# A change to a kernel

A Trainium2 kernel in Tile. Each change is traced through the code before it is run; then its result is given, and at the end why.

## The inputs

From the reference program:

~~~python
D_MODEL = 1024
BATCH = 1
SEQ = 256
DEPTH = 2
MIX_WIDTH = D_MODEL
ATTN_WIDTH = MIX_WIDTH // 2
HGRN_WIDTH = MIX_WIDTH - ATTN_WIDTH
HEAD_DIM = 64
N_ATTN_HEADS = ATTN_WIDTH // HEAD_DIM
HGRN_EXPAND = 64
N_HGRN_HEADS = HGRN_WIDTH // HGRN_EXPAND
HGRN_VDIM = HGRN_WIDTH // N_HGRN_HEADS
DILATED_PATTERNS = ((128, 1), (512, 4), (2048, 16))
ATTN_BLOCK = 128
HGRN_CHUNK = 64
ROPE_THETA = 10000.0
N_EXPERTS = 16
N_GROUPS = 4
EXPERTS_PER_GROUP = N_EXPERTS // N_GROUPS
TOP_K = 2
D_FF_EXPERT = 512
RMS_EPS = 1e-6
IN_COLS = 3 * ATTN_WIDTH + 4 * HGRN_WIDTH
kernel_name = 'hybrid_dilated_attn_hgrn2_grouped_moe_adaln'
_drawn_inputs = setup_inputs
def setup_inputs(seed: int = 0) -> dict:
    key = jax.random.key(seed)
    ks = jax.random.split(key, 16)
    D, E, F = D_MODEL, N_EXPERTS, D_FF_EXPERT
    offsets = jax.random.randint(ks[2], (BATCH, 1), 0, 1024, dtype=jnp.int32)
    positions = (offsets + jnp.arange(SEQ, dtype=jnp.int32)[None, :]).astype(jnp.int32)
    return {
        'x': jax.random.normal(ks[0], (BATCH, SEQ, D), jnp.float32),
        'c': jax.random.normal(ks[1], (BATCH, D), jnp.float32),
        'positions': positions,
        'w_in': jax.random.normal(ks[3], (DEPTH, D, IN_COLS), jnp.float32) * D ** -0.5,
        'w_out': jax.random.normal(ks[4], (DEPTH, MIX_WIDTH, D), jnp.float32) * MIX_WIDTH ** -0.5,
        'attn_norm': 1.0 + 0.05 * jax.random.normal(ks[5], (DEPTH, ATTN_WIDTH), jnp.float32),
        'hgrn_norm': 1.0 + 0.05 * jax.random.normal(ks[6], (DEPTH, HGRN_WIDTH), jnp.float32),
        'lb_params': 0.5 * jax.random.normal(ks[7], (DEPTH, HGRN_WIDTH), jnp.float32),
        'ada_w': jax.random.normal(ks[8], (DEPTH, D, 6 * D), jnp.float32) * (0.5 * D ** -0.5),
        'ada_b': 0.02 * jax.random.normal(ks[9], (DEPTH, 6 * D), jnp.float32),
        'w_router': jax.random.normal(ks[10], (D, E), jnp.float32) * D ** -0.5,
        'b_router': 0.01 * jax.random.normal(ks[11], (E,), jnp.float32),
        'w_gate': jax.random.normal(ks[12], (DEPTH, E, D, F), jnp.float32) * D ** -0.5,
        'w_up': jax.random.normal(ks[13], (DEPTH, E, D, F), jnp.float32) * D ** -0.5,
        'w_down': jax.random.normal(ks[14], (DEPTH, E, F, D), jnp.float32) * F ** -0.5,
        'final_norm': 1.0 + 0.05 * jax.random.normal(ks[15], (D,), jnp.float32),
    }
def setup_inputs(seed=0):
    import zlib
    import numpy as np
    out = dict(_drawn_inputs(seed))
    spreads = {}
    factors = {'hgrn_norm': 2.862, 'lb_params': 4.71}
    for name, (base, spread) in spreads.items():
        noise = np.random.default_rng([zlib.crc32(name.encode()), seed]).standard_normal(out[name].shape)
        drawn = base * np.exp(spread * noise) if base else spread * noise
        out[name] = __import__('jax').numpy.asarray(drawn.astype(out[name].dtype))
    for name, factor in factors.items():
        out[name] = (out[name] * factor).astype(out[name].dtype)
    return out
~~~

## The kernel

This version passes the check below. Parts that the changes do not touch are left out, as marked.

~~~python
from contextlib import ExitStack, nullcontext
import concourse.bass as bass
import concourse.tile as tile
from concourse import mybir
from concourse._compat import with_exitstack
from concourse.bass_isa import ReduceOp
F32 = mybir.dt.float32
I32 = mybir.dt.int32
F32R = mybir.dt.float32r
AF = mybir.ActivationFunctionType
ALU = mybir.AluOpType
AX = mybir.AxisListType
P = 128
D = 1024
S = 256
L = 2
NE = 16
FF = 512
EPS = 1e-6
BIG = 1000.0
SHARES = ((96, 32), (96, 32), (96, 32), (64, 64), (64, 64), (64, 64))
NF = 4
NV = NE - NF
GF = NF // 2
MIX_SLOTS = 8
MOE_EXTRA = 7
SPLIT_BUFS = 4
TWO_PI = 6.283185307179586
C_ID = 0
C_ONE = 128
C_INVF = 256
C_INC = 288
C_EARLY = 292
C_BIAS = 292
C_U = 676
C_IOTA = 804
C_LM = 1060
C_LO = 1508
C_LIM = 1524
C_KEY = 1540
C_NUM = 1556
C_CAP = 1572
C_POW = 1588
C_N = 1604
class Ring:
    def __init__(self, tc, pool, nslots):
        self.nc = tc.nc
        self.free = []
        self.extra = set()
        self.bound = 0
        self.gate = 0
        self.specs = []
        self.issued = []
        self.n_issued = 0
        self.count = 0
        self.add(pool, nslots)
    def add(self, pool, n, extra=False):
        for _ in range(n):
            self.lend(pool, f"w{self.count}", extra)
            self.count += 1
    def lend(self, pool, tag, extra=True):
        self.free.append((pool, tag))
        if extra:
            self.extra.add((pool, tag))
    def pump(self):
        while self.n_issued < len(self.specs):
            keys = [k for k in self.free if self.n_issued < self.bound or k not in self.extra]
            if not keys or self.n_issued >= self.gate:
                break
            key = keys[0]
            self.free.remove(key)
            pool, tag = key
            label, width, src = self.specs[self.n_issued]
            t = pool.tile([P, 2048], F32, tag=tag, name=f"{tag}_{self.n_issued}")
            v = t.rearrange("p (a b) -> p a b", b=width)
            self.nc.sync.dma_start(v, src() if callable(src) else src)
            self.issued.append((key, label, v))
            self.n_issued += 1
    def drop_extra(self):
        assert all(k in self.free for k in self.extra)
        self.free = [k for k in self.free if k not in self.extra]
        self.extra = set()
    def take(self, label):
        for i, (key, lab, v) in enumerate(self.issued):
            if lab == label:
                del self.issued[i]
                return key, v
        raise KeyError(label)
    def release(self, key):
        self.free.append(key)
        self.pump()
HF, HQ, AQ, AK, AV, HI, HG = 4, 3, 0, 1, 2, 5, 6
@with_exitstack
def tile_trunk(ctx: ExitStack, tc: tile.TileContext, x, c, positions, w_in, w_out, attn_norm,
# ... lines 95 to 97 left out
    pe, ve, ac, gp = nc.tensor, nc.vector, nc.scalar, nc.gpsimd
    cp = ctx.enter_context(tc.tile_pool(name="cp", bufs=1))
    mp = ctx.enter_context(tc.tile_pool(name="mp", bufs=1))
    wp = ctx.enter_context(tc.tile_pool(name="wp", bufs=1))
    pp = ctx.enter_context(tc.tile_pool(name="pp", bufs=2, space=bass.MemoryType.PSUM))
    ps_n = [0]
    def psum(tag):
        ps_n[0] += 1
        return pp.tile([P, 512], F32, tag=tag, name=f"{tag}_{ps_n[0]}")
    ring = Ring(tc, wp, MIX_SLOTS)
    lp = ctx.enter_context(tc.tile_pool(name="lp", bufs=1))
    def spec8(label, src):
        v = src.rearrange("(p j) f -> p j f", j=8)
        return [(label + (h,), 512, v[:, 4 * h:4 * h + 4, :]) for h in range(2)]
    def spec4(label, src, perm):
        v = src.rearrange(perm, p=P)
        return [(label + (h,), 1024, v[:, 2 * h:2 * h + 2, :]) for h in range(2)]
    def add_ada(l, b):
        ring.specs += spec8(("ada", l, b), ada_w[l, :, b * 512:(b + 1) * 512])
    ORDER = (HF, HQ, AQ, AK, AV, HI, HG)
    ADA_AFTER = {HF: (4,), HQ: (), AQ: (5,), AK: (6,), AV: (7,), HI: (8,), HG: (9,)}
    ROUTES = (("pe",) * 6, ("pe","pe","pe","pe","ve","ve"))
    COL_AFTER = {HF: (), HQ: (), AQ: (0,), AK: (1,), AV: (2,), HI: (3,), HG: ()}
    expert = {}
    def expert_spec(nm, w, l, g, i, h):
        def src():
            if g < GF:
                v = w[l, 2 * g + i]
            else:
                v = w[l, bass.ds(expert[l](g, i), 1)].rearrange("o a b -> (o a) b")
            if nm == "d":
                return v.rearrange("(p j) d -> p j d", j=4)[:, :, 512 * h:512 * h + 512]
            return v.rearrange("(p j) f -> p j f", j=8)[:, 4 * h:4 * h + 4, :]
        return ((nm, l, g, i, h), 512, src)
# ... lines 132 to 155 left out
    cs = cp.tile([P, C_N], F32, name="cs")
    X = cp.tile([P, 2, D], F32, name="X")
    cT = cp.tile([P, 8], F32, name="cT")
    brow = cp.tile([P, 512], F32, name="brow")
    posi = cp.tile([P, 2], I32, name="posi")
    wr = cp.tile([P, 8, NE], F32, name="wr")
    br = cp.tile([P, NE], F32, name="br")
    prow = cp.tile([32, P], F32, name="prow")
    pcol = cp.tile([P, 24], F32, name="pcol")
# ... lines 165 to 167 left out
    ring.gate = 2
# ... lines 169 to 171 left out
    ring.gate = 4
# ... lines 173 to 178 left out
    ring.gate = 8
# ... lines 180 to 184 left out
    ring.gate = gates[0]
    lbp = pcol[:, 0:8].rearrange("p (l g) -> p l g", l=L)
    gains = pcol[:, 8:24].rearrange("p (k l g) -> p k l g", k=2, l=L)
    ident = cs[:, C_ID:C_ID + 128]
    abias = cs[:, C_BIAS:C_BIAS + 384]
    umat = cs[:, C_U:C_U + 128]
    ones = cs[:, C_ONE:C_ONE + 128]
# ... lines 192 to 202 left out
    mhalf = cp.tile([P, 4], F32, name="mhalf")
    gp.memset(mhalf, -0.5)
    cact = cp.tile([P, 8], F32, name="cact")
    cz = cp.tile([P, 8, 32], F32, name="cz")
    gp.memset(cz, 0.0)
    ac.activation(cact, cT, AF.Sigmoid)
    ve.tensor_tensor(cact, cact, cT, op=ALU.mult)
    ve.tensor_copy(cz[:, :, 0], cact)
    lb = cp.tile([P, L, 4], F32, name="lb")
    oml = cp.tile([P, L, 4], F32, name="oml")
    def lower_bounds():
# ... lines 214 to 216 left out
        tmp4 = cp.tile([P, 4], F32, name="tmp4")
        mx4 = cp.tile([P, 4], F32, name="mx4")
# ... lines 219 to 230 left out
    cosf = cp.tile([P, 2, 64], F32, name="cosf")
    sinf = cp.tile([P, 2, 64], F32, name="sinf")
    def rope_tables():
        posf = cp.tile([P, 2], F32, name="posf")
        ang = cp.tile([P, 2, 32], F32, name="ang")
        kk = cp.tile([P, 2, 32], F32, name="kk")
        ve.tensor_copy(posf, posi)
        for tt in range(2):
# ... lines 239 to 241 left out
        ve.tensor_scalar(kk, kk, magic, None, op0=ALU.subtract)
# ... lines 243 to 247 left out
        ac.activation(kk, ang, AF.Sin, scale=0.5)
        ve.tensor_tensor(kk, kk, kk, op=ALU.mult)
# ... lines 250 to 252 left out
    mcol = cp.tile([P, 4, 8], F32, name="mcol")
    modB = {}
    ssum = cp.tile([P, 4], F32, name="ssum")
    rstd = cp.tile([P, 4], F32, name="rstd")
    def rsqrt_of(dst, src, n):
        gp.tensor_scalar(dst, src, 1.0 / n, EPS, op0=ALU.mult, op1=ALU.add)
        return gp.tensor_tensor(dst, dst, mhalf[:, :dst.shape[1]], op=ALU.pow)
    def ada_rows(l, b, tag):
        ps = psum(tag)
        for r in range(2):
            key, w = ring.take(("ada", l, b, r))
            for t in range(4):
                pe.matmul(ps[32 * t:32 * t + 32, :], cz[:, r * 4 + t, :], w[:, t, :], start=(r == 0), stop=(r == 1),
                          tile_position=(0, 32 * t))
            ring.release(key)
        acc = mp.tile([P, 512], F32, tag="acc", name=f"acc{l}_{b}")
        k = l * 12 + b
        ve.scalar_tensor_tensor(acc, brow, ident[:, k:k + 1], ps, op0=ALU.mult, op1=ALU.add)
        return acc
    def ada_init(l, b, tag, eng):
        acc = mp.tile([P, 512], F32, tag=tag, name=f"{tag}{l}_{b}")
        k = l * 12 + b
        eng.tensor_scalar(acc, brow, ident[:, k:k + 1], None, op0=ALU.mult)
        return acc
    def ada_rows_ve(l, b, out):
        acc = ada_init(l, b, "accn", ve)
        for r in range(2):
            key, w = ring.take(("ada", l, b, r))
            for t in range(4):
                j = r * 4 + t
                ve.scalar_tensor_tensor(acc, w[:, t, :], cact[:, j:j + 1], acc, op0=ALU.mult, op1=ALU.add)
                if t == 3:
                    ring.release(key)
                yield
        out.append(acc)
    def ada_rows_ap(l, b, out):
        acc = ada_init(l, b, "acc", gp)
        for r in range(2):
            key, w = ring.take(("ada", l, b, r))
            for t in range(4):
                j = r * 4 + t
                ac.activation(w[:, t, :], w[:, t, :], AF.Copy, scale=cact[:, j:j + 1])
                gp.tensor_tensor(acc, acc, w[:, t, :], op=ALU.add)
                if t == 3:
                    ring.release(key)
                yield
        out.append(acc)
    def ada_col(b, acc, tag):
        pst = psum(tag)
        w, half = {0: 0, 1: 1, 3: 2, 4: 3}[b // 2], b % 2
        av = acc.rearrange("k (m e) -> k m e", e=8)
        hs = slice(64 * half, 64 * half + 64)
        for j in range(8):
            pe.matmul(pst[hs, j:j + 1], av[:, :, j], ones[:, 0:1], start=True, stop=True,
                      tile_position=(0, 64 * half))
        ve.tensor_copy(mcol[hs, w, :], pst[hs, 0:8])
    def ada_cols(l):
        prev = None
        for b in range(4):
            acc = ada_rows(l, b, "at")
            if prev is not None:
                ada_col(*prev, "mm")
            prev = (b, acc)
        ada_col(*prev, "mm")
    def ada_block(l, b, route, spread):
        w, half = b // 2 - 2, b % 2
        if half == 0:
            if w == 1:
                pair = mp.tile([P, 2, D], F32, tag="mod12", name=f"mod12_{l}")
                modB[1], modB[2] = pair[:, 0, :], pair[:, 1, :]
            elif w != 2:
                modB[w] = mp.tile([P, D], F32, tag="mod0", name=f"mod{w}_{l}")
        if route == "pe":
            acc = ada_rows(l, b, "at")
            yield
        else:
            box = []
            yield from (ada_rows_ap if route == "ap" else ada_rows_ve)(l, b, box)
            acc = box[0]
        dst = modB[w][:, half * 512:(half + 1) * 512]
        if spread == "pe":
            ps = psum("at")
            pe.matmul(ps, ones, acc, start=True, stop=True)
            ac.activation(dst, ps, AF.Copy)
        else:
            gp.partition_all_reduce(dst, acc, P, ReduceOp.add)
        if w in (1, 2):
            ada_col(b, acc, "at")
        yield
    nrm = cp.tile([P, 2], F32, name="nrm")
    nsum = cp.tile([P, 2, 2], F32, name="nsum")
    def square_half(tt, hf):
        junk = mp.tile([P, 512], F32, tag="acc", name="junk")
        ac.activation(junk, X[:, tt, hf * 512:(hf + 1) * 512], AF.Square, accum_out=nsum[:, tt, hf:hf + 1])
    def norm_scale():
        ve.tensor_reduce(nrm, nsum, axis=AX.X, op=ALU.add)
        return rsqrt_of(nrm, nrm, D)
    def norm_all():
        for tt in range(2):
            for hf in range(2):
                square_half(tt, hf)
        return norm_scale()
    def rms_stat(junk, tt):
        ac.activation(junk, X[:, tt, :], AF.Square, accum_out=ssum[:, tt:tt + 1])
        rsqrt_of(rstd[:, tt:tt + 1], ssum[:, tt:tt + 1], D)
    halves = ((0, 64, 0), (64, 128, 1))
    def mixing(l, sp, carry, scaled):
        xh = mp.tile([P, 2, D], F32, tag="h", name=f"xh{l}")
        pss = [psum(t) for t in ("tr", "tr", "hg", "hg")]
        for tt in range(2):
# ... lines 363 to 370 left out
        F = sp.tile([P, 4, S], F32, tag="F", name="F")
        K = sp.tile([P, 4, S], F32, tag="K", name="K")
        Q = sp.tile([P, 4, 2, S], F32, tag="Q", name="Q")
        VG = mp.tile([P, 2048], F32, tag="h", name=f"VG{l}")
        Vh = VG[:, 0:1024].rearrange("p (t e) -> p t e", t=2)
        G = VG[:, 1024:2048].rearrange("p (g t) -> p g t", g=4)
        V = sp.tile([P, 2, 512], F32, tag="V", name="V")
        QT = sp.tile([P, 4, 2, S], F32, tag="QT", name="QT")
        KT = sp.tile([P, 4, S], F32, tag="KT", name="KT")
        ST0 = sp.tile([P, 8, S], F32, tag="ST0", name="ST0")
        ST1 = sp.tile([P, 8, P], F32, tag="ST1", name="ST1")
# ... lines 382 to 390 left out
        held = {}
        n_split = [0]
        def split_next():
# ... lines 394 to 397 left out
            lab, j, c0, last = pieces[i]
            if lab not in held:
                held[lab] = ring.take(lab)
            key, wt = held[lab]
            src = wt[:, j, c0:c0 + 512]
            hi = lp.tile([P, 512], F32R, tag="whi", bufs=SPLIT_BUFS, name="whi")
            lo = lp.tile([P, 512], F32R, tag="wlo", bufs=SPLIT_BUFS, name="wlo")
            ac.activation(hi, src, AF.Copy)
            (gp if i % 3 == 2 and 3 < i < 56 else ve).tensor_tensor(lo, src, hi.bitcast(F32), op=ALU.subtract)
            splits.append((hi, lo))
            if last:
                ring.release(key)
        def next_split(ahead=True):
            if not splits:
                split_next()
            r = splits.pop(0)
            if ahead:
                split_next()
            return r
        for _ in range(SPLIT_BUFS - 1):
            split_next()
        hH = lp.tile([P, 8, S], F32R, tag="hH", name="hH")
        hL = lp.tile([P, 8, S], F32R, tag="hL", name="hL")
        for j in range(8):
            ps = pss[j // 2][:, (j % 2) * 256:(j % 2) * 256 + 256]
            sc_, sh_ = mcol[:, 1, j:j + 1], mcol[:, 0, j:j + 1]
            t_ = lp.tile([P, S], F32, tag="rt1", bufs=2, name="t32")
            ac.activation(hH[:, j, :], ps, AF.Identity, scale=sc_, bias=sh_)
            ve.scalar_tensor_tensor(t_, ps, sc_, hH[:, j, :].bitcast(F32), op0=ALU.mult, op1=ALU.subtract)
            ve.tensor_scalar(hL[:, j, :], t_, sh_, None, op0=ALU.add)
        def mm3(ps, aH, aL, bH, bL, first, last):
            pe.matmul(ps, aH, bH, start=first, stop=False)
            pe.matmul(ps, aH, bL, start=False, stop=False)
            pe.matmul(ps, aL, bH, start=False, stop=last)
        def chan_major():
            pss = [psum("mm"), psum("mm")]
            for j in range(8):
                hi, lo = next_split()
                for cg in range(4):
                    cc = slice(cg * 128, (cg + 1) * 128)
                    o = pss[cg // 2][:, (cg % 2) * 256:(cg % 2) * 256 + 256]
                    mm3(o, hi[:, cc], lo[:, cc], hH[:, j, :], hL[:, j, :], j == 0 and cg % 2 == 0, j == 7 and cg % 2 == 1)
                if j < 7:
                    yield None
            yield [ps.rearrange("p (i t) -> p i t", i=2) for ps in pss]
        def tok_major():
            pss = [psum("mm"), psum("mm")]
            for j in range(8):
                hi, lo = next_split()
                for tt in range(2):
                    tk = slice(tt * 128, (tt + 1) * 128)
                    mm3(pss[tt], hH[:, j, tk], hL[:, j, tk], hi, lo, j == 0, j == 7)
                if j < 7:
                    yield None
            yield pss
        def rotary_store(pss, which):
            raws = []
            for tt in range(2):
                t1 = lp.tile([P, 8, 64], F32, tag="rt1", bufs=2, name="rt1")
                ac.activation(t1, pss[tt].rearrange("p (h e) -> p h e", e=64), AF.Copy)
                raws.append(t1)
            for tt in range(2):
                t1 = raws[tt]
                t2 = sp.tile([P, 8, 64], F32, tag="rt2", bufs=2, name="rt2")
# ... lines 462 to 512 left out
        def rotaries():
            for which in range(2):
                while len(state.get("rot", ())) <= which:
                    yield
                for _ in state["rot"][which]:
                    yield
            state["qk"] = True
        def hgrn_scores():
# ... lines 521 to 536 left out
            for lv in range(7):
                h = 1 << lv
                nb = 64 // h
                ntot = sp.tile([P, 4, S // (2 * h)], F32, tag=f"tot{lv}", name=f"tot{lv}") if lv < 6 else None
# ... lines 541 to 574 left out
        AT = sp.tile([P, 4, S], F32, tag="AT", name="AT")
        rng = ((0, 128), (128, 384))
        def attention():
# ... lines 578 to 581 left out
            def finish(hh, sc, po):
                cg, hd = hh // 2, hh % 2
                pt = psum("tr")
                for i in range(3):
                    pe.transpose(pt[:, i * 128:(i + 1) * 128], sc[:, i * 128:(i + 1) * 128], ident)
                et = sp.tile([P, 384], F32, tag="et", bufs=2, name="et")
                ac.activation(et, pt[:, 0:384], AF.Copy)
                yield
                hs = slice(cg * 128 + hd * 64, cg * 128 + hd * 64 + 64)
                o = po[hd * 64:hd * 64 + 64, 0:256]
                pe.matmul(o, V[:, 0, hs], et[:, 0:256], start=True, stop=False, tile_position=(0, hd * 64))
                pe.matmul(o[:, 128:256], V[:, 1, hs], et[:, 256:384], start=False, stop=True,
                          tile_position=(0, hd * 64))
                if hd == 1:
                    ac.activation(AT[:, cg, :], po[:, 0:256], AF.Copy)
            for hh in range(9):
                if hh < 8:
# ... lines 599 to 602 left out
                    sc = sp.tile([P, 384], F32, tag="sc", bufs=2, name="sc")
                    mx = sp.tile([P, 2], F32, tag="mx", bufs=2, name="mx")
                    dn = sp.tile([P, 2], F32, tag="dn", bufs=2, name="dn")
# ... lines 606 to 625 left out
        def stats(sq, k):
            st = psum("tr")
            for tt in range(2):
                for cg in range(4):
                    pe.matmul(st[:, tt:tt + 1], sq[:, cg, tt * 128:(tt + 1) * 128], ones[:, 0:1], start=(cg == 0),
                              stop=(cg == 3))
            ve.tensor_copy(ssum[:, k:k + 2], st[:, 0:2])
            rsqrt_of(rstd[:, k:k + 2], ssum[:, k:k + 2], 512)
        def hgrn_out():
            while "vh" not in state or "tree" not in state:
                yield
            M32 = state["M32"] = sp.tile([P, 4, S], F32, tag="Q", name="M32")
            sqR = sp.tile([P, 4, S], F32, tag="K", name="sqR")
# ... lines 639 to 651 left out
        def ada_rest():
            for i, b in enumerate(ORDER):
                for a in ADA_AFTER[b]:
                    while n_split[0] < 8 * i + 8:
                        yield
                    yield from ada_block(l, a, ROUTES[l][a - 4], "gp")
        def ada_next():
            for i, b in enumerate(ORDER):
                for a in COL_AFTER[b]:
                    while n_split[0] < 8 * i + 8:
                        yield
                    box = []
                    yield from ada_rows_ve(l + 1, a, box)
                    ada_col(a, box[0], "at")
                    yield
        def run(gens):
            gens = list(gens)
            while gens:
                gens = [g for g in gens if next(g, gens) is not gens]
# ... lines 671 to 674 left out
        for i, _ in enumerate(inproj()):
# ... lines 676 to 678 left out
                next(gens[2], None)
            next(ada, None)
        run(gens)
        tiny = sp.tile([P, 1], F32, tag="mx", bufs=2, name="tiny")
        with tc.issue_after(state["exp"].ins):
            ac.activation(tiny, ones[:, 0:1], AF.Sigmoid)
            for cgp, ps in enumerate(state["G"]):
                sig = ac.activation(G[:, 2 * cgp:2 * cgp + 2, :], ps, AF.Sigmoid)
        MH = lp.tile([P, 8, S], F32R, tag="hH", name="MH")
        ML = lp.tile([P, 8, S], F32R, tag="hL", name="ML")
# ... lines 689 to 692 left out
        sqA = sp.tile([P, 4, S], F32, tag="F", name="sqA")
# ... lines 694 to 696 left out
        for c in range(0, 4, 2):
            cc = slice(4 + c, 6 + c)
            ve.tensor_tensor(M32[:, c:c + 2, :], M32[:, c:c + 2, :], G[:, c:c + 2, :], op=ALU.mult)
            ac.activation(MH[:, cc, :], M32[:, c:c + 2, :], AF.Copy)
            ve.tensor_tensor(ML[:, cc, :], M32[:, c:c + 2, :], MH[:, cc, :].bitcast(F32), op=ALU.subtract)
        stats(sqA, 0)
        run([ada])
        carry.update(MH=MH, ML=ML, mm3=mm3, next_split=next_split)
    def out_proj(l, MH, ML, mm3, next_split):
        def add_x(ps, tt, hf, k, eng):
            ds_ = slice(hf * 512, (hf + 1) * 512)
            u = lp.tile([P, 512], F32, tag="rt1", bufs=2, name="u")
            ve.scalar_tensor_tensor(u, ps, rstd[:, k:k + 1], modB[0][:, ds_], op0=ALU.mult, op1=ALU.mult)
            eng.tensor_tensor(X[:, tt, ds_], X[:, tt, ds_], u, op=ALU.add)
        pss = [psum(t) for t in ("mm", "mm", "at", "at")]
        for cg in range(4):
            for hf in range(2):
                hi, lo = next_split()
                for tt in range(2):
                    tk = slice(tt * 128, (tt + 1) * 128)
                    mm3(pss[tt * 2 + hf], MH[:, cg, tk], ML[:, cg, tk], hi, lo, cg == 0, cg == 3)
        for tt in range(2):
            for hf in range(2):
                add_x(pss[tt * 2 + hf], tt, hf, tt, gp)
        for hf in range(2):
            ws = [next_split(False) for cg in range(4)]
            pss = [psum("mm") for tt in range(2)]
            for tt in range(2):
                tk = slice(tt * 128, (tt + 1) * 128)
                for cg, (hi, lo) in enumerate(ws):
                    mm3(pss[tt], MH[:, 4 + cg, tk], ML[:, 4 + cg, tk], hi, lo, cg == 0, cg == 3)
                add_x(pss[tt], tt, hf, 2 + tt, ve)
    def router_weights(sp):
        wrs = sp.tile([P, 8, NE], F32, tag="wrs", name="wrs")
        wrt = sp.tile([P, 8, NE], F32, tag="wrt", name="wrt")
        lcon = sp.tile([P, NE], F32, tag="lcon", name="lcon")
        ve.tensor_tensor(wrs, wr, mcol[:, 3, :, None].to_broadcast([P, 8, NE]), op=ALU.mult)
        ve.tensor_tensor(wrt, wr, mcol[:, 2, :, None].to_broadcast([P, 8, NE]), op=ALU.mult)
        ve.tensor_reduce(lcon, wrt.rearrange("p j e -> p e j"), axis=AX.X, op=ALU.add)
        ps = psum("tr")
        pe.matmul(ps[:, 0:NE], ones, lcon, start=True, stop=True)
        ve.tensor_tensor(lcon, ps[:, 0:NE], br, op=ALU.add)
        return wrs, lcon
    def norm2(l, xT, wrs):
        h2 = mp.tile([P, 2, D], F32, tag="h", name=f"h2{l}")
        lg = psum("hg")
        for tt in range(2):
            tk = slice(tt * 128, (tt + 1) * 128)
            for jq in range(2):
                ps = psum("tr")
                for i in range(4):
                    pe.transpose(ps[:, i * 128:(i + 1) * 128], X[:, tt, 4 * jq + i::8], ident)
                (ac.copy if jq else ve.tensor_copy)(xT[:, 4 * jq:4 * jq + 4, tk], ps.rearrange("p (i t) -> p i t", i=4))
            for j in range(8):
                done = pe.matmul(lg[:, tt * NE:(tt + 1) * NE], xT[:, j, tk], wrs[:, j, :], start=(j == 0), stop=(j == 7))
            rms_stat(h2[:, tt, :], tt)
        for tt in range(2):
            ve.scalar_tensor_tensor(h2[:, tt, :], X[:, tt, :], rstd[:, tt:tt + 1], modB[2], op0=ALU.mult,
                                    op1=ALU.mult)
            gp.tensor_tensor(h2[:, tt, :], h2[:, tt, :], modB[1], op=ALU.add)
        return h2, lg, done
    def router(lg, lcon, sp):
        def t(shape, name):
            return sp.tile([P] + shape, F32, tag=name, name=name)
        e = t([8, 4], "e")
        ef = e.rearrange("p (t g) i -> p t (g i)", t=2)
        m2 = t([2, 1], "m2")
        for tt in range(2):
            ve.scalar_tensor_tensor(ef[:, tt, :], lg[:, tt * NE:(tt + 1) * NE], rstd[:, tt:tt + 1], lcon, op0=ALU.mult,
                                    op1=ALU.add)
        ve.tensor_reduce(m2[:, :, 0], ef, axis=AX.X, op=ALU.max)
        ve.tensor_tensor(ef, ef, m2.to_broadcast([P, 2, 16]), op=ALU.subtract)
        ac.activation(e, e, AF.Exp)
        ve.tensor_reduce(m2[:, :, 0], ef, axis=AX.X, op=ALU.add)
        ve.reciprocal(m2, m2)
        ve.tensor_tensor(ef, ef, m2.to_broadcast([P, 2, 16]), op=ALU.mult)
        def ahead(v, n, nm, limit):
            a4, b4 = t([n, 4, 4], nm + "a"), t([n, 4, 4], nm + "b")
            r = t([n, 4], nm + "r")
            vj = v[:, :, None, :].to_broadcast([P, n, 4, 4])
            vi = v[:, :, :, None].to_broadcast([P, n, 4, 4])
            ve.tensor_tensor(a4, vj, vi, op=ALU.is_ge)
            ve.tensor_tensor(a4, a4, lo4[:, None].to_broadcast([P, n, 4, 4]), op=ALU.mult)
            ve.tensor_tensor(b4, a4, a4.rearrange("p n i j -> p n j i"), op=ALU.subtract)
            ve.tensor_reduce(r, b4, axis=AX.X, op=ALU.add)
            ve.tensor_tensor(r, r, limit[:, None, :].to_broadcast([P, n, 4]), op=ALU.is_lt)
            return r
        cw = t([8, 4], "cw")
        sel = ahead(e, 8, "q", lim2)
        ve.tensor_tensor(cw, e, sel, op=ALU.mult)
        gs = t([8], "gs")
        ve.tensor_reduce(gs, cw, axis=AX.X, op=ALU.add)
        gsel = ahead(gs.rearrange("p (t g) -> p t g", t=2), 2, "g", lim1).rearrange("p t g -> p (t g)")[:, :, None]
        ve.tensor_tensor(sel, sel, gsel.to_broadcast([P, 8, 4]), op=ALU.mult)
        rk = t([2, 16], "rk")
# ... lines 792 to 798 left out
        ve.tensor_tensor(gr, gr, gsel, op=ALU.mult)
        ve.tensor_tensor(cw, cw, gr.to_broadcast([P, 8, 4]), op=ALU.mult)
        ve.scalar_tensor_tensor(rk, sf, -BIG, pk[:, 0:32].rearrange("p (t e) -> p t e", t=2), op0=ALU.mult,
                                op1=ALU.add)
        cwf = cw.rearrange("p (t g) i -> p t (g i)", t=2)
        def order():
# ... lines 805 to 824 left out
            idi = sp.tile([P, n], I32, tag="idi", name="idi")
# ... lines 826 to 833 left out
        def excess(cnt, oh):
# ... lines 835 to 838 left out
            codei = sp.tile([P, 2], I32, tag="codei", name="codei")
# ... lines 840 to 844 left out
            ve.scalar_tensor_tensor(bits[:, 1, :], cap, 128.0, cnt, op0=ALU.add, op1=ALU.is_lt)
            ve.tensor_tensor(bits, bits, pow2[:, None, :].to_broadcast([P, 2, 16]), op=ALU.mult)
            ve.tensor_reduce(codef, bits, axis=AX.X, op=ALU.add)
            ve.tensor_copy(codei, codef)
            return cap, codei
        return rk, cwf, order, excess
    def moe(l, sp, h2, lg, lcon, done):
        hH = lp.tile([P, 2, D], F32R, tag="hH", name="h2H")
        hL = lp.tile([P, 2, D], F32R, tag="hL", name="h2L")
        rk, cw, order, excess = router(lg, lcon, sp)
        def one_hot(dst, cols, parts, base=0):
            for tt in range(2):
                for (a, b), col in zip(parts, cols):
                    ve.tensor_scalar(dst[:, tt, a:b], iota[:, base:base + b - a], col[:, tt:tt + 1], None,
                                     op0=ALU.is_equal)
        def wide(n, cols, name):
            return [lp.tile([P, 512 // cols, cols], F32, tag="whi", bufs=SPLIT_BUFS, name=name) for _ in range(n)]
        def work(shape, dt, name):
            return lp.tile([P] + shape, dt, tag="wlo", bufs=SPLIT_BUFS, name=name)
        def gather_one(Pm):
            hg = wide(2, P, "hg")
            for jb in range(2):
                ps = psum("tr")
                for jj in range(4):
                    for tt in range(2):
                        pe.matmul(ps[:, jj * 128:(jj + 1) * 128], h2[:, tt, jb * 4 + jj::8], Pm[:, tt, :].bitcast(F32),
                                  start=(tt == 0), stop=(tt == 1))
                (ac.copy if jb else ve.tensor_copy)(hg[jb], ps.rearrange("p (j s) -> p j s", j=4))
            return [hg[j // 4][:, j % 4, :] for j in range(8)]
# ... lines 874 to 886 left out
        def slots(Pm, wcols, parts):
            Pf = Pm.bitcast(F32)
            sc = lp.tile([P, S], F32R, tag="rt1", bufs=2, name="scat")
            cws = sp.tile([P, 1], F32, tag="cws", bufs=2, name="cws")
# ... lines 891 to 900 left out
        def tiles(parts):
            r = []
            for i, (a, b) in enumerate(parts):
                while a < b:
                    n = next(n for n in (128, 64, 32) if a % n == 0 and a + n <= b)
                    r.append((i, a, n))
                    a += n
            return r
        def mm_tiles(ps, lhs, ws, ts_, first, last):
            for i, a, n in ts_:
                pe.matmul(ps[a:a + n, :], lhs[:, a:a + n], ws[i], start=first, stop=last,
                          tile_position=(0, a) if n < 128 else None)
        def proj(ps, hg, w, ts_):
            for j in range(8):
                mm_tiles(ps, hg[j], [w[j // 4][i][:, j % 4, :] for i in range(len(w[0]))], ts_, j == 0, j == 7)
        def gate(hg, wg, ts_):
            pg = psum("mm")
            proj(pg, hg, wg, ts_)
            a = work([FF], F32, "a")
            ac.activation(a, pg, AF.Silu)
            return a
        def up(hg, wu, a, ts_, fill=None):
            pu = psum("mm")
            proj(pu, hg, wu, ts_)
            ve.tensor_tensor(a, a, pu, op=ALU.mult)
            if fill:
                fill()
            pt = psum("tr")
            for jj in range(4):
                pe.transpose(pt[:, jj * 128:(jj + 1) * 128], a[:, jj::4], ident)
            aT = work([4, P], F32, "aT")
            ac.activation(aT, pt.rearrange("p (j s) -> p j s", j=4), AF.Copy)
            return aT
        def down(aT, wd, ts_, hf):
            ps = psum("hg")
            for jj in range(4):
                mm_tiles(ps, aT[:, jj, :], [w[:, jj, :] for w in wd[hf]], ts_, jj == 0, jj == 3)
            return ps
        def weigh(yy, ps, cws, hf):
            u = mp.tile([P, 512], F32, tag="accn", name="u")
            ve.scalar_tensor_tensor(u, ps, cws, modB[3][:, hf * 512:(hf + 1) * 512], op0=ALU.mult, op1=ALU.mult)
            ac.activation(yy[:, 0, :], u, AF.Copy)
            ve.tensor_tensor(yy[:, 1, :], u, yy[:, 0, :].bitcast(F32), op=ALU.subtract)
        def scatter(yy, sc, hf, tt):
            ds_ = slice(hf * 512, (hf + 1) * 512)
            ps = psum("at")
            for i in range(2):
                pe.matmul(ps, sc[:, tt * 128:(tt + 1) * 128], yy[:, i, :], start=(i == 0), stop=(i == 1))
            ve.tensor_tensor(X[:, tt, ds_], X[:, tt, ds_], ps, op=ALU.add)
        def take4(nm, g):
            r = [[ring.take((nm, l, g, i, h)) for i in range(2)] for h in range(2)]
            return [k for row in r for k, _ in row], [[v for _, v in row] for row in r]
# ... lines 953 to 962 left out
        def number(g, i):
            k = NV - 1 - (g - GF) if i else g - GF
            if k not in loaded:
                loaded[k] = nc.sync.value_load(idi[0:1, k:k + 1], min_val=NF, max_val=15)
            return loaded[k]
        expert[l] = number
        ring.gate = gates[l + 1] if l + 1 < L else len(ring.specs)
        ring.pump()
        for q, (n, _) in enumerate(SHARES):
            cols[q + GF] = ([rp[:, :, k] for k in (q, NV - 1 - q)], [wp_[:, :, k] for k in (q, NV - 1 - q)],
                            ((0, n), (n, 128)))
        for tt in range(2):
            ac.activation(hH[:, tt, :], h2[:, tt, :], AF.Copy)
            gp.tensor_tensor(hL[:, tt, :], h2[:, tt, :], hH[:, tt, :].bitcast(F32), op=ALU.subtract)
        with tc.issue_after(marks[0].ins), tc.issue_after(marks[1].ins):
            for b in (10, 11):
                for _ in ada_block(l, b, "pe", "pe"):
                    pass
        sl = {0: slots(Pm0, cols[0][1], even)}
        cap, codei = excess(cnt, oh)
        prev = None
        for g in range(8):
# ... lines 985 to 990 left out
            aT = up(hgs.pop(g), wu, a0, ts_, prev)
            for k in ku:
                ring.release(k)
            if g == 0:
                Pm = work([2, P], F32R, "Pm1")
                one_hot(Pm, cols[1][0], cols[1][2])
                hgs[1] = gather_one(Pm)
# ... lines 998 to 1007 left out
            yy = mp.tile([P, 2, 2, 512], F32R, tag="h", name="yy")
            sc, cws = sl.pop(g)
            for hf in range(2):
                weigh(yy[:, hf], down(aT, wd, ts_, hf), cws, hf)
                for k in kd[2 * hf:2 * hf + 2]:
                    ring.release(k)
            def fin(yy, sc, last=False):
                for hf in range(2):
                    for tt in range(2):
                        scatter(yy[:, hf], sc, hf, tt)
                        if last:
                            square_half(tt, hf)
            prev = (lambda yy, sc: lambda last=False: fin(yy, sc, last))(yy, sc)
        prev(True)
        scaled = norm_scale()
        code = [nc.values_load(codei[0:1, i:i + 1], min_val=0, max_val=65535) for i in range(2)]
        whole = ((0, 128),)
        with tc.If(code[0] > 0):
            ve.tensor_tensor(rk, rk, cap[:, None, :].to_broadcast([P, 2, 16]), op=ALU.subtract)
            for e in range(NE):
                with tc.If(((code[0] >> e) & 1) > 0):
                    ws = {}
                    for nm, w in (("g", w_gate), ("u", w_up), ("d", w_down)):
# ... lines 1031 to 1033 left out
                        for h in range(2):
                            t_ = sp.tile([P, 2048], F32, tag=ring_tags[len(ws) * 2 - 2 + h], name="wx")
# ... lines 1036 to 1039 left out
                    def more(p):
                        Px = work([2, P], F32R, "Px")
                        one_hot(Px, [rk[:, :, e]], whole, p * 128)
                        hg = wide(2, P, "hgx")
                        for jb in range(2):
                            ps = psum("tr")
                            for jj in range(4):
                                o = ps[:, jj * 128:(jj + 1) * 128]
                                for tt in range(2):
                                    pe.matmul(o, hH[:, tt, jb * 4 + jj::8], Px[:, tt, :], start=(tt == 0), stop=False)
                                    pe.matmul(o, hL[:, tt, jb * 4 + jj::8], Px[:, tt, :], start=False, stop=(tt == 1))
                            ac.copy(hg[jb], ps.rearrange("p (j s) -> p j s", j=4))
                        hg = [hg[j // 4][:, j % 4, :] for j in range(8)]
                        sc_, cws_ = slots(Px, [cw[:, :, e]], whole)
                        ts_ = tiles(whole)
                        aT_ = up(hg, ws["u"], gate(hg, ws["g"], ts_), ts_)
                        for hf in range(2):
                            yy_ = mp.tile([P, 2, 512], F32R, tag="h", name="yyx")
                            weigh(yy_, down(aT_, ws["d"], ts_, hf), cws_, hf)
                            for tt in range(2):
                                scatter(yy_, sc_, hf, tt)
                    more(0)
                    with tc.If(((code[1] >> e) & 1) > 0):
                        more(1)
            norm_all()
        return scaled
    scaled = norm_all()
    for l in range(L):
        carry = {}
        with tc.tile_pool(name=f"mix{l}", bufs=1) as sp:
            mixing(l, sp, carry, scaled)
        with tc.tile_pool(name=f"moe{l}", bufs=1) as sp:
            ring.bound = bounds[l]
            ring_tags = [f"w{ring.count + i}" for i in range(MOE_EXTRA)]
            ring.add(sp, MOE_EXTRA - 1, True)
            ring.pump()
            xT = sp.tile([P, 8, S], F32, tag=ring_tags[-1], name="xT")
            wrs, lcon = router_weights(sp)
            out_proj(l, **carry)
            h2, lg, done = norm2(l, xT, wrs)
            ring.add(sp, 1, True)
            ring.lend(mp, "mod12")
            ring.pump()
            scaled = moe(l, sp, h2, lg, lcon, done)
            ring.drop_extra()
    xo = mp.tile([P, 2, D], F32, tag="h", name="xo")
    fn = mp.tile([P, D], F32, tag="mod0", name="fn")
    ac.dma_start(fn, final_norm[None, :].to_broadcast([P, D]))
    ov = out[0].rearrange("(t p) d -> p t d", p=P)
    for tt in range(2):
        for hf in range(2):
            ds_ = slice(hf * 512, (hf + 1) * 512)
            ve.scalar_tensor_tensor(xo[:, tt, ds_], X[:, tt, ds_], nrm[:, tt:tt + 1], fn[:, ds_], op0=ALU.mult,
                                    op1=ALU.mult)
            (ac if hf else nc.sync).dma_start(ov[:, tt, ds_], xo[:, tt, ds_])
def _caps():
    caps = [64] * 16
    for q, pair in enumerate(SHARES):
        caps[NF + q], caps[NE - 1 - q] = pair
    return caps
def _constants():
# ... lines 1101 to 1104 left out
    def bias(q, k):
        d = q - k
        n = ((d >= 0) & (d <= 128)).astype(int) + ((d >= 0) & (d % 4 == 0)) + ((d >= 0) & (d % 16 == 0))
        return np.where(n > 0, 8.0 * np.log(np.maximum(n, 1)), -1e30)
# ... lines 1109 to 1131 left out
_INS = ['x', 'c', 'positions', 'w_in', 'w_out', 'attn_norm', 'hgrn_norm', 'lb_params', 'ada_w', 'ada_b',
        'w_router', 'b_router', 'w_gate', 'w_up', 'w_down', 'final_norm']
_OUTS = [((1, 256, 1024), 'float32')]
def kernel(**inputs):
# ... lines 1136 to 1144 left out
    for name, a in named:
        arrays[f"in_{name}_dram"] = a
        args.append(nc.dram_tensor(f"in_{name}_dram", a.shape, _mybir.dt.from_np(a.dtype), kind="ExternalInput").ap())
    for i, (shape, dtype) in enumerate(_OUTS):
        dt = _mybir.dt.from_np(_np.dtype(dtype))
        args.append(nc.dram_tensor(f"out_{i}_dram", shape, dt, kind="ExternalOutput").ap())
# ... lines 1151 to 1156 left out
~~~

## The check

Each version is built for the chip and then run in the instruction-level simulator with its race detector on. The run must end, and the outputs must be finite and agree with the reference within bounds. A version can fail by a data race, a semaphore race, a deadlock, NaN or inf, wrong values, a read of memory that it has not written, or a refusal by the build. The simulator fills memory that was never written with NaN and refuses most reads of bytes that still belong to an earlier tile. Tile gives a tile its slot at its first write; tiles of one tag take their slots in the order in which the code first writes them, while other ready work may be reordered; a deadlock over slots is found when the kernel is built.

## Change 1, to the kernel above

~~~diff
--- before.py
+++ after.py
@@ -257,7 +257,7 @@
     def rsqrt_of(dst, src, n):
         gp.tensor_scalar(dst, src, 1.0 / n, EPS, op0=ALU.mult, op1=ALU.add)
         return gp.tensor_tensor(dst, dst, mhalf[:, :dst.shape[1]], op=ALU.pow)
-    def ada_rows(l, b, tag):
+    def ada_rows(l, b, tag, bare=False):
         ps = psum(tag)
         for r in range(2):
             key, w = ring.take(("ada", l, b, r))
@@ -267,7 +267,10 @@
             ring.release(key)
         acc = mp.tile([P, 512], F32, tag="acc", name=f"acc{l}_{b}")
         k = l * 12 + b
-        ve.scalar_tensor_tensor(acc, brow, ident[:, k:k + 1], ps, op0=ALU.mult, op1=ALU.add)
+        if bare:
+            ac.activation(acc, ps, AF.Copy)
+        else:
+            ve.scalar_tensor_tensor(acc, brow, ident[:, k:k + 1], ps, op0=ALU.mult, op1=ALU.add)
         return acc
     def ada_init(l, b, tag, eng):
         acc = mp.tile([P, 512], F32, tag=tag, name=f"{tag}{l}_{b}")
@@ -323,7 +326,7 @@
             elif w != 2:
                 modB[w] = mp.tile([P, D], F32, tag="mod0", name=f"mod{w}_{l}")
         if route == "pe":
-            acc = ada_rows(l, b, "at")
+            acc = ada_rows(l, b, "at", w == 3)
             yield
         else:
             box = []
@@ -332,7 +335,9 @@
         dst = modB[w][:, half * 512:(half + 1) * 512]
         if spread == "pe":
             ps = psum("at")
-            pe.matmul(ps, ones, acc, start=True, stop=True)
+            k = l * 12 + b
+            pe.matmul(ps, ident[:, k:k + 1].to_broadcast([P, P]), brow, start=True, stop=False)
+            pe.matmul(ps, ones, acc, start=False, stop=True)
             ac.activation(dst, ps, AF.Copy)
         else:
             gp.partition_all_reduce(dst, acc, P, ReduceOp.add)
@@ -340,6 +345,7 @@
             ada_col(b, acc, "at")
         yield
     nrm = cp.tile([P, 2], F32, name="nrm")
+    tiny = cp.tile([P, 1], F32, name="tiny")
     nsum = cp.tile([P, 2, 2], F32, name="nsum")
     def square_half(tt, hf):
         junk = mp.tile([P, 512], F32, tag="acc", name="junk")
@@ -402,8 +408,8 @@
             src = wt[:, j, c0:c0 + 512]
             hi = lp.tile([P, 512], F32R, tag="whi", bufs=SPLIT_BUFS, name="whi")
             lo = lp.tile([P, 512], F32R, tag="wlo", bufs=SPLIT_BUFS, name="wlo")
-            ac.activation(hi, src, AF.Copy)
-            (gp if i % 3 == 2 and 3 < i < 56 else ve).tensor_tensor(lo, src, hi.bitcast(F32), op=ALU.subtract)
+            held["hi"] = ac.activation(hi, src, AF.Copy)
+            (gp if i % 3 == 2 and 3 < i < 56 or i == 63 else ve).tensor_tensor(lo, src, hi.bitcast(F32), op=ALU.subtract)
             splits.append((hi, lo))
             if last:
                 ring.release(key)
@@ -679,7 +685,6 @@
                 next(gens[2], None)
             next(ada, None)
         run(gens)
-        tiny = sp.tile([P, 1], F32, tag="mx", bufs=2, name="tiny")
         with tc.issue_after(state["exp"].ins):
             ac.activation(tiny, ones[:, 0:1], AF.Sigmoid)
             for cgp, ps in enumerate(state["G"]):
@@ -701,8 +706,10 @@
             ve.tensor_tensor(ML[:, cc, :], M32[:, c:c + 2, :], MH[:, cc, :].bitcast(F32), op=ALU.subtract)
         stats(sqA, 0)
         run([ada])
-        carry.update(MH=MH, ML=ML, mm3=mm3, next_split=next_split)
-    def out_proj(l, MH, ML, mm3, next_split):
+        carry.update(MH=MH, ML=ML, mm3=mm3, next_split=next_split, held=held)
+    ADD_ENG = ((ve, ve), (gp, ve))
+    XM_ENG = ((gp, gp), (ve, ve))
+    def out_proj(l, h2, MH, ML, mm3, next_split, held):
         def add_x(ps, tt, hf, k, eng):
             ds_ = slice(hf * 512, (hf + 1) * 512)
             u = lp.tile([P, 512], F32, tag="rt1", bufs=2, name="u")
@@ -725,7 +732,13 @@
                 tk = slice(tt * 128, (tt + 1) * 128)
                 for cg, (hi, lo) in enumerate(ws):
                     mm3(pss[tt], MH[:, 4 + cg, tk], ML[:, 4 + cg, tk], hi, lo, cg == 0, cg == 3)
-                add_x(pss[tt], tt, hf, 2 + tt, ve)
+                add_x(pss[tt], tt, hf, 2 + tt, ADD_ENG[hf][tt])
+                square_half(tt, hf)
+            for tt in range(2):
+                ds_ = slice(hf * 512, (hf + 1) * 512)
+                XM_ENG[hf][tt].tensor_tensor(h2[:, tt, ds_], X[:, tt, ds_], modB[2][:, ds_], op=ALU.mult)
+        with tc.issue_after(held["hi"].ins):
+            ac.activation(tiny, ones[:, 0:1], AF.Exp)
     def router_weights(sp):
         wrs = sp.tile([P, 8, NE], F32, tag="wrs", name="wrs")
         wrt = sp.tile([P, 8, NE], F32, tag="wrt", name="wrt")
@@ -737,8 +750,7 @@
         pe.matmul(ps[:, 0:NE], ones, lcon, start=True, stop=True)
         ve.tensor_tensor(lcon, ps[:, 0:NE], br, op=ALU.add)
         return wrs, lcon
-    def norm2(l, xT, wrs):
-        h2 = mp.tile([P, 2, D], F32, tag="h", name=f"h2{l}")
+    def norm2(l, h2, xT, wrs):
         lg = psum("hg")
         for tt in range(2):
             tk = slice(tt * 128, (tt + 1) * 128)
@@ -747,14 +759,15 @@
                 for i in range(4):
                     pe.transpose(ps[:, i * 128:(i + 1) * 128], X[:, tt, 4 * jq + i::8], ident)
                 (ac.copy if jq else ve.tensor_copy)(xT[:, 4 * jq:4 * jq + 4, tk], ps.rearrange("p (i t) -> p i t", i=4))
+        norm_scale()
+        for tt in range(2):
+            tk = slice(tt * 128, (tt + 1) * 128)
             for j in range(8):
                 done = pe.matmul(lg[:, tt * NE:(tt + 1) * NE], xT[:, j, tk], wrs[:, j, :], start=(j == 0), stop=(j == 7))
-            rms_stat(h2[:, tt, :], tt)
-        for tt in range(2):
-            ve.scalar_tensor_tensor(h2[:, tt, :], X[:, tt, :], rstd[:, tt:tt + 1], modB[2], op0=ALU.mult,
-                                    op1=ALU.mult)
-            gp.tensor_tensor(h2[:, tt, :], h2[:, tt, :], modB[1], op=ALU.add)
-        return h2, lg, done
+        ve.scalar_tensor_tensor(h2[:, 0, :], h2[:, 0, :], nrm[:, 0:1], modB[1], op0=ALU.mult, op1=ALU.add)
+        ac.activation(h2[:, 1, :], h2[:, 1, :], AF.Copy, scale=nrm[:, 1:2])
+        gp.tensor_tensor(h2[:, 1, :], h2[:, 1, :], modB[1], op=ALU.add)
+        return lg, done
     def router(lg, lcon, sp):
         def t(shape, name):
             return sp.tile([P] + shape, F32, tag=name, name=name)
@@ -762,11 +775,13 @@
         ef = e.rearrange("p (t g) i -> p t (g i)", t=2)
         m2 = t([2, 1], "m2")
         for tt in range(2):
-            ve.scalar_tensor_tensor(ef[:, tt, :], lg[:, tt * NE:(tt + 1) * NE], rstd[:, tt:tt + 1], lcon, op0=ALU.mult,
+            ve.scalar_tensor_tensor(ef[:, tt, :], lg[:, tt * NE:(tt + 1) * NE], nrm[:, tt:tt + 1], lcon, op0=ALU.mult,
                                     op1=ALU.add)
         ve.tensor_reduce(m2[:, :, 0], ef, axis=AX.X, op=ALU.max)
         ve.tensor_tensor(ef, ef, m2.to_broadcast([P, 2, 16]), op=ALU.subtract)
-        ac.activation(e, e, AF.Exp)
+        ex = ac.activation(e, e, AF.Exp)
+        with tc.issue_after(ex.ins):
+            ac.activation(tiny, ones[:, 0:1], AF.Silu)
         ve.tensor_reduce(m2[:, :, 0], ef, axis=AX.X, op=ALU.add)
         ve.reciprocal(m2, m2)
         ve.tensor_tensor(ef, ef, m2.to_broadcast([P, 2, 16]), op=ALU.mult)
@@ -847,11 +862,11 @@
             ve.tensor_reduce(codef, bits, axis=AX.X, op=ALU.add)
             ve.tensor_copy(codei, codef)
             return cap, codei
-        return rk, cwf, order, excess
+        return rk, cwf, order, excess, ex
     def moe(l, sp, h2, lg, lcon, done):
         hH = lp.tile([P, 2, D], F32R, tag="hH", name="h2H")
         hL = lp.tile([P, 2, D], F32R, tag="hL", name="h2L")
-        rk, cw, order, excess = router(lg, lcon, sp)
+        rk, cw, order, excess, ex = router(lg, lcon, sp)
         def one_hot(dst, cols, parts, base=0):
             for tt in range(2):
                 for (a, b), col in zip(parts, cols):
@@ -972,7 +987,8 @@
             cols[q + GF] = ([rp[:, :, k] for k in (q, NV - 1 - q)], [wp_[:, :, k] for k in (q, NV - 1 - q)],
                             ((0, n), (n, 128)))
         for tt in range(2):
-            ac.activation(hH[:, tt, :], h2[:, tt, :], AF.Copy)
+            with tc.issue_after(ex.ins):
+                ac.activation(hH[:, tt, :], h2[:, tt, :], AF.Copy)
             gp.tensor_tensor(hL[:, tt, :], h2[:, tt, :], hH[:, tt, :].bitcast(F32), op=ALU.subtract)
         with tc.issue_after(marks[0].ins), tc.issue_after(marks[1].ins):
             for b in (10, 11):
@@ -991,6 +1007,10 @@
             aT = up(hgs.pop(g), wu, a0, ts_, prev)
             for k in ku:
                 ring.release(k)
+            if g == 7 and l == L - 1:
+                pool, tag = ring.free[0]
+                fn = pool.tile([P, 2048], F32, tag=tag, name="fn")[:, 0:D]
+                nc.sync.dma_start(fn, final_norm[None, :].to_broadcast([P, D]))
             if g == 0:
                 Pm = work([2, P], F32R, "Pm1")
                 one_hot(Pm, cols[1][0], cols[1][2])
@@ -1020,6 +1040,16 @@
             prev = (lambda yy, sc: lambda last=False: fin(yy, sc, last))(yy, sc)
         prev(True)
         scaled = norm_scale()
+        def finish():
+            for hf in range(2):
+                for tt in range(2):
+                    ds_ = slice(hf * 512, (hf + 1) * 512)
+                    (ve if tt else gp).tensor_tensor(xo[:, tt, ds_], X[:, tt, ds_], fn[:, ds_], op=ALU.mult)
+        if l == L - 1:
+            xo = mp.tile([P, 2, D], F32, tag="h", name="xo")
+            finish()
+        else:
+            xo = None
         code = [nc.values_load(codei[0:1, i:i + 1], min_val=0, max_val=65535) for i in range(2)]
         whole = ((0, 128),)
         with tc.If(code[0] > 0):
@@ -1062,7 +1092,9 @@
                     with tc.If(((code[1] >> e) & 1) > 0):
                         more(1)
             norm_all()
-        return scaled
+            if l == L - 1:
+                finish()
+        return scaled, xo
     scaled = norm_all()
     for l in range(L):
         carry = {}
@@ -1075,23 +1107,23 @@
             ring.pump()
             xT = sp.tile([P, 8, S], F32, tag=ring_tags[-1], name="xT")
             wrs, lcon = router_weights(sp)
-            out_proj(l, **carry)
-            h2, lg, done = norm2(l, xT, wrs)
+            h2 = mp.tile([P, 2, D], F32, tag="h", name=f"h2{l}")
+            out_proj(l, h2, **carry)
+            lg, done = norm2(l, h2, xT, wrs)
             ring.add(sp, 1, True)
             ring.lend(mp, "mod12")
             ring.pump()
-            scaled = moe(l, sp, h2, lg, lcon, done)
+            scaled, xo = moe(l, sp, h2, lg, lcon, done)
             ring.drop_extra()
-    xo = mp.tile([P, 2, D], F32, tag="h", name="xo")
-    fn = mp.tile([P, D], F32, tag="mod0", name="fn")
-    ac.dma_start(fn, final_norm[None, :].to_broadcast([P, D]))
     ov = out[0].rearrange("(t p) d -> p t d", p=P)
-    for tt in range(2):
-        for hf in range(2):
+    for hf in range(2):
+        for tt in range(2):
             ds_ = slice(hf * 512, (hf + 1) * 512)
-            ve.scalar_tensor_tensor(xo[:, tt, ds_], X[:, tt, ds_], nrm[:, tt:tt + 1], fn[:, ds_], op0=ALU.mult,
-                                    op1=ALU.mult)
-            (ac if hf else nc.sync).dma_start(ov[:, tt, ds_], xo[:, tt, ds_])
+            if tt:
+                ve.tensor_scalar(xo[:, tt, ds_], xo[:, tt, ds_], nrm[:, tt:tt + 1], None, op0=ALU.mult)
+            else:
+                ac.activation(xo[:, tt, ds_], xo[:, tt, ds_], AF.Copy, scale=nrm[:, tt:tt + 1])
+            (ac if tt else nc.sync).dma_start(ov[:, tt, ds_], xo[:, tt, ds_])
 def _caps():
     caps = [64] * 16
     for q, pair in enumerate(SHARES):
~~~

### Trace

1. The hunks in order.
 - `ada_rows` gains `bare`: `acc` (mp "acc") becomes a copy of `ps`.
 - `ada_block`: the bias is added by a matmul of an `ident` column broadcast against `brow`, into the "at" bank.
 - `tiny` moves to `cp`, 4 bytes per partition.
 - `split_next` keeps `held["hi"]`, and piece 63 subtracts on `gp`.
 - `carry` passes `held`. `out_proj` takes `h2`, adds `square_half`, a multiply by `modB[2]` and an Exp on `tiny`.
 - `norm2` uses `norm_scale()` and `nrm`; its logits are written after both transposes.
 - The router reads `nrm` and returns `ex`; a Silu on `tiny` follows it. The `hH` copies issue after `ex`.
 - At g == 7 of layer 1, `fn` takes the tag of `ring.free[0]`.
 - `finish()` writes `xo` (mp, tag "h") before `tc.If`, and again inside it.
 - `moe` returns `xo`. The tail scales `xo` in place and stores it.

2. Is dropping the bias in `ada_rows` consistent? `w == 3` means b = 10 or 11. `moe` calls those blocks with route "pe" and spread "pe". The new matmul gives sum over p of ident[p,k]·brow[p,n], which is brow[k,n]. The old path put brow[k] in row k of `acc`, and the ones matmul summed it. The two results are equal. Blocks 4 to 9 have w of 0 to 2, so `bare` is False and spread is "gp".

3. Is that accumulation legal? The first matmul has start=True and the second start=False over the same 512 columns, which is one bank. The weights operand has a step of 0 along the free dimension and all are SBUF fp32. `acc` is written by ScalarE from PSUM. This closes on those operands.

4. Is PSUM row content complete in the bare copy? `ada_rows` writes 32*t to 32*t+32 for t = 0..3, with `cz` zero outside column 0, so all 128 rows are finite and the ones matmul sums them.

5. Does the `tiny` change lose a write? It is a `cp` tile written four ways by ScalarE and never read. `held["hi"]` is set by each split. At the Exp all 72 pieces have been asked for, since the w_out loops call `next_split` 8 times and then 4 per half. The key "hi" does not collide with labels, which are tuples as `ring.take` uses them. Part of `split_next` is left out; this holds on the printed line.

6. Is `square_half` run on final X? The first loop adds the first product to every quarter of X. In the second, `add_x(pss[tt], tt, hf, ...)` precedes `square_half(tt, hf)` for (0,0), (1,0), (0,1), (1,1). All four `nsum` entries are written before `norm_scale()` reads them. `nsum` has columns [tt, hf], and `tensor_reduce` along X gives `nrm[:, tt]`. Its junk is mp "acc" with a single writer and no reader.

7. Does `h2` equal the old value? Old: X·rstd·modB[2] + modB[1]. New: X·modB[2] in `out_proj`, then ·nrm and + modB[1]. For tt=0 one VectorE instruction does both; for tt=1 ScalarE scales and `gp` adds. modB[1] and modB[2] are filled by blocks 6 to 9, and `run([ada])` ends mixing. GpSimd touches only SBUF. `h2` takes tag "h" after VG, whose last read is the G multiply in mixing, so its first write can be granted.

8. Is `nrm` reused too soon? The router reads it and the next write is `norm_scale()` after `prev(True)`. The tracked dependency orders them. The removed `rms_stat` was the only writer of `rstd` in `norm2`, and the router now reads `nrm`. Logits for both tt share one "hg" bank: tt=0 finishes its group of 8 before tt=1 starts, so clearing bits loses nothing.

9. Where does `fn` sit? `ring.free[0]` is not removed from `free`, but the last layer's gate is `len(ring.specs)`. If all specs have been issued, no later pump takes the slot. Inside the If, "wx" uses `ring_tags[0..5]` and `finish()` reads `fn` after that. If `free[0]` were one of those six tags, `wx` would wait for a tile read later. The order of specs and some releases are left out, so this stays possible and unproved.

10. Who else uses tag "h" while `xo` lives? `mp` is opened with bufs=1, so "h" has one slot. In layer 1 the order of first writes is:
 - `yy` of g = 7, read by `prev(True)`.
 - `xo`, first written by `finish()` before `code` is loaded.
 - `yy_ = mp.tile([P, 2, 512], F32R, tag="h", name="yyx")` inside `more(0)`, first written by `weigh`.

 After the expert loop, `finish()` writes `xo` again, and the tail reads `xo` for the scale and the stores.

11. Can `yyx` be granted the slot? The slot is freed by the release of `xo`, which depends on all accessors of `xo`. Those include the second `finish()` and the four output DMAs. They come after `norm_all()` in the If, which needs X as changed by `scatter(yy_, ...)`, which needs `yyx`. So `yyx` waits for `xo`, `xo` for `finish()`, `finish()` for X, and X for `yyx`. This is a cycle.

12. Does the runtime condition help? `tc.If(code[0] > 0)` is evaluated on the device, but the body is traced and scheduled at build for e = 0..15 whatever the counts. Before the change `xo` was allocated after `moe` returned, behind every `yyx`. Layer 0 has `xo = None` and builds no such cycle; layer 1 always does.

13. The tail itself: `(ac if tt else nc.sync)` stores follow an in-place scale by `nrm`, and `norm_all()` in the If refreshes `nrm`. The values would be right: X·fn·nrm.

14. Weighing. The arithmetic rewrites close. The `fn` slot is an open risk of the same kind. The certain fault is the single "h" slot held by `xo` across the overflow path that needs it for `yyx`. The forecast is a slot deadlock reported when layer 1 is scheduled.

Verdict before the run: it deadlocks (chance of passing: 6 in 100).

### Result

The version deadlocked.

~~~text
DeadlockException: Deadlock detected!
Tile wx_11430 (needed by I-11419, BassTileConditionalBlock from kernel.py::1058) is waiting for a slot of tag 'w15' of pool 'moe1' (bufs=1); all of that tag's slots are held by fn_11328.
If the tiles on a line above must be live at the same time, raise bufs= for their tag or give some of them another tag.
  line 1183, in kernel: with _tile.TileContext(nc, schedule_with_timeline_sim=True) as tc:
~~~

## Trying a fix

Step 9 left this open; the message settles it. Tags `w0` to `w7` are the `wp` slots, layer 0 adds `w8` to `w14`, so layer 1 has `ring_tags` `w15` to `w21`. `ring.free[0]` gave `fn` `w15`, the tag of the first `wx`. `fn` is read by `finish()` after the expert loop inside the `tc.If`, so `wx` waits for a tile whose last reader follows it. `fn` needs a slot that the overflow path never takes: a free one outside `ring.extra`, thus in `wp`. The message does not mention steps 10 and 11, but their cycle is the same slip: `xo` holds "h" where `yyx` needs it. `yyx` can take "mod12", whose borrowed weights are finished by then.

~~~diff
--- before.py
+++ after.py
@@ -1009,5 +1009,5 @@
                 ring.release(k)
             if g == 7 and l == L - 1:
-                pool, tag = ring.free[0]
+                pool, tag = next(k for k in ring.free if k not in ring.extra)
                 fn = pool.tile([P, 2048], F32, tag=tag, name="fn")[:, 0:D]
                 nc.sync.dma_start(fn, final_norm[None, :].to_broadcast([P, D]))
@@ -1085,5 +1085,5 @@
                         aT_ = up(hg, ws["u"], gate(hg, ws["g"], ts_), ts_)
                         for hf in range(2):
-                            yy_ = mp.tile([P, 2, 512], F32R, tag="h", name="yyx")
+                            yy_ = mp.tile([P, 2, 512], F32R, tag="mod12", name="yyx")
                             weigh(yy_, down(aT_, ws["d"], ts_, hf), cws_, hf)
                             for tt in range(2):
~~~

`fn` and `xo` now hold slots that nothing in the `tc.If` asks for. After the `ku` releases of g = 7 likely only four down-projection slots are held, so at least four of the eight `wp` slots are free. `yyx` needs 4 KiB per partition of the 8 KiB in "mod12", so no space is added; `modB[1]` and `modB[2]` are no longer read there. Left-out releases, and a fault hidden behind the deadlock, remain the risk. Chance of passing: 83 in 100.

The patched version passed the check.

The run confirms that the two moves together end the deadlock over slots with the outputs in bounds; it was not run on a chip. It cures the fault and keeps the change whole. Moving `yyx` was not tested alone, and layer 1's "mod12" pair now follows layer 0's `yyx`. "the tag of the first `wx`" and "finished by then" rest partly on left-out lines, so both are only likely.

## Why change 1 failed

The rule, from `bufs=1` and from first writes fixing who holds a slot: a slot passes on only after the last access of its tile, and the body of the If is scheduled at build whatever `code[0]` holds at run time. Before the change, `fn` in "mod0" and `xo` in "h" were both first written after `moe` returned, behind every tile of the overflow path.

On a chip. The build stops while the instructions are being ordered, so no program exists and nothing reaches a chip.

The trace in hindsight. The forecast of a deadlock was right, but its leading cause was not the reported one: steps 10, 11 and 14 rested on `xo` and `yyx` in tag "h". Step 9 had the real pair and left it "possible and unproved". Step 14's "The certain fault is the single "h" slot" names another slot than the message. The "h" cycle follows from the same rule and is likely real, but was not run alone; the patched version lacks it, since `yyx` moved to "mod12". Step 5's "written four ways by ScalarE" is not borne out: the printed lines write `tiny` with three functions, Sigmoid, Exp and Silu. Steps 5 and 9 leaned on left-out lines.

To carry over. When a tile is given another slot or a longer life, work out which pool and tag it gets, and check that no tile that has to be first written after it and before its last access, as `wx` and `yyx` have to be before the `finish()` that reads X, needs that slot, unless the tag has another buffer free by then. Count the tiles inside a conditional block too.
